# A change to a kernel

A Trainium2 kernel in Tile. Each change is traced through the code before it is run; then its result is given, and at the end why.

## The inputs

From the reference program:

~~~python
D_MODEL = 1024
BATCH = 1
SEQ = 1024
DEPTH = 2
HEAD_DIM = 64
D_ATTN = D_MODEL // 2
ATTN_HEADS = D_ATTN // HEAD_DIM
Q_BLOCK = 128
D_CONV = D_MODEL // 4
CONV_K = 3
D_POOL = D_MODEL // 4
POOL_WINDOWS = (2, 4, 8, 16)
POOL_GROUPS = len(POOL_WINDOWS)
POOL_GROUP_DIM = D_POOL // POOL_GROUPS
POOL_OUT_DIM = D_MODEL // POOL_GROUPS
N_BRANCHES = 3
D_FF = -(-8 * D_MODEL // (3 * 256)) * 256
EPS = 1e-6
IN_SIZES = (D_ATTN, D_ATTN, D_ATTN, ATTN_HEADS, D_CONV, D_CONV, D_CONV, D_POOL, N_BRANCHES * D_MODEL)
D_IN = sum(IN_SIZES)
IN_SPLITS = tuple(int(v) for v in np.cumsum(IN_SIZES)[:-1])
kernel_name = "fox_conv_pool_gated_hybrid"
_drawn_inputs = setup_inputs
def setup_inputs(seed: int = 0) -> dict:
    key = jax.random.key(seed)
    ks = jax.random.split(key, 16)
    nrm = lambda k, shape, fan_in: jax.random.normal(k, shape, jnp.float32) * (fan_in ** -0.5)
    return {
        "x": jax.random.normal(ks[0], (BATCH, SEQ, D_MODEL), jnp.float32),
        "norm_mix_g": 1.0 + 0.02 * jax.random.normal(ks[1], (DEPTH, D_MODEL), jnp.float32),
        "w_in": nrm(ks[2], (DEPTH, D_MODEL, D_IN), D_MODEL),
        "forget_b": jax.random.uniform(ks[3], (DEPTH, ATTN_HEADS), jnp.float32, 2.0, 5.0),
        "q_norm_g": 1.0 + 0.02 * jax.random.normal(ks[4], (DEPTH, HEAD_DIM), jnp.float32),
        "k_norm_g": 1.0 + 0.02 * jax.random.normal(ks[5], (DEPTH, HEAD_DIM), jnp.float32),
        "w_attn_out": nrm(ks[6], (DEPTH, D_ATTN, D_MODEL), D_ATTN),
        "conv_w": nrm(ks[7], (DEPTH, CONV_K, D_CONV), CONV_K),
        "w_conv_out": nrm(ks[8], (DEPTH, D_CONV, D_MODEL), D_CONV),
        "pool_w": nrm(ks[9], (DEPTH, POOL_GROUPS, POOL_GROUP_DIM, POOL_OUT_DIM), POOL_GROUP_DIM),
        "pool_scale": 1.0 + 0.1 * jax.random.normal(ks[10], (DEPTH, D_MODEL), jnp.float32),
        "w_o": nrm(ks[11], (DEPTH, D_MODEL, D_MODEL), D_MODEL),
        "norm_ffn_g": 1.0 + 0.02 * jax.random.normal(ks[12], (DEPTH, D_MODEL), jnp.float32),
        "w_ffn_in": nrm(ks[13], (DEPTH, D_MODEL, 2 * D_FF), D_MODEL),
        "w_ffn_out": nrm(ks[14], (DEPTH, D_FF, D_MODEL), D_FF),
    }
def setup_inputs(seed=0):
    import zlib
    import numpy as np
    out = dict(_drawn_inputs(seed))
    spreads = {}
    factors = {'q_norm_g': 8.0, 'k_norm_g': 8.0, 'norm_ffn_g': 3.173}
    for name, (base, spread) in spreads.items():
        noise = np.random.default_rng([zlib.crc32(name.encode()), seed]).standard_normal(out[name].shape)
        drawn = base * np.exp(spread * noise) if base else spread * noise
        out[name] = __import__('jax').numpy.asarray(drawn.astype(out[name].dtype))
    for name, factor in factors.items():
        out[name] = (out[name] * factor).astype(out[name].dtype)
    return out
~~~

## The kernel

This version passes the check below. Parts that the changes do not touch are left out, as marked.

~~~python
from collections import deque
from contextlib import ExitStack
import concourse.bass as bass
import concourse.tile as tile
from concourse import mybir
from concourse._compat import with_exitstack
from concourse.masks import make_identity
F32 = mybir.dt.float32
F32R = mybir.dt.float32r
AF = mybir.ActivationFunctionType
ALU = mybir.AluOpType
PSUM = bass.MemoryType.PSUM
DRAM = bass.MemoryType.DRAM
P = 128
S = 1024
D = 1024
KT = D // P
NH = 2
HN = S // NH
L = 2
HEADS = 8
HD = 64
PAIRS = HEADS // 2
DIN = 5640
OFF_Q, OFF_K, OFF_V, OFF_F = 0, 512, 1024, 1536
OFF_CX, OFF_CB, OFF_CC, OFF_PX, OFF_G = 1544, 1800, 2056, 2312, 2568
DFF = 2816
FB = DFF // P
EPS = 1e-6
NEG = -1.0e30
GROUPS = [(0, 2), (2, 5), (7, 5), (12, 5), (17, 5)]
OUT_COLS = {2: 4, 4: 2, 5: 1}
LOOK = 2
FINE = 4
QDEF = 5
# ... lines 36 to 41 stand in the diff
        self.fine = fine
        self.run = run
@with_exitstack
def trunk_kernel(ctx: ExitStack, tc: tile.TileContext, x, norm_mix_g, w_in, forget_b, q_norm_g, k_norm_g,
                 w_attn_out, conv_w, w_conv_out, pool_w, pool_scale, w_o, norm_ffn_g, w_ffn_in, w_ffn_out, out):
    nc = tc.nc
    V, A, G, T = nc.vector, nc.scalar, nc.gpsimd, nc.tensor
    const = ctx.enter_context(tc.tile_pool(name="const", bufs=1))
    dr = ctx.enter_context(tc.tile_pool(name="dr", bufs=1, space=DRAM))
    ps = ctx.enter_context(tc.tile_pool(name="ps", bufs=1, space=PSUM))
    idf = const.tile([P, P], F32, name="idf")
    make_identity(nc, idf)
    idr = const.tile([P, P], F32R, name="idr")
    V.tensor_copy(out=idr, in_=idf)
    cst = ExitStack()
    sp_ = cst.enter_context(tc.tile_pool(name="cst", bufs=1))
    stage = sp_.tile([P, P], F32, name="stage")
    maskr = const.tile([P, P], F32R, name="maskr")
    G.memset(stage, 0.0)
    G.affine_select(out=stage, in_=stage, pattern=[[-1, P]], compare_op=ALU.is_ge, fill=NEG, base=0,
                    channel_multiplier=1)
    V.tensor_copy(out=maskr, in_=stage)
    stage1 = sp_.tile([P, P], F32, name="stage1")
    G.memset(stage1, 1.0)
    ones = const.tile([P, P], F32R, name="ones")
    V.tensor_copy(out=ones, in_=stage1)
    stage2 = sp_.tile([P, P], F32, name="stage2")
    G.memset(stage2, 0.0)
    G.memset(stage2[0:64, 0:64], 1.0)
    G.memset(stage2[64:128, 64:128], 1.0)
    bones = const.tile([P, P], F32R, name="bones")
    V.tensor_copy(out=bones, in_=stage2)
    eps8 = const.tile([P, 1], F32, name="eps8")
    G.memset(eps8, EPS * D / P)
    def columns(src, n, name):
        t = const.tile([P, L, n], F32, name=name)
        nc.sync.dma_start(out=t, in_=src.rearrange("l (k p) -> p l k", p=P))
        return t
    gm = const.tile([P, L, KT], F32, name="gm")
    gf = const.tile([P, L, KT], F32, name="gf")
    psc = const.tile([P, L, KT], F32, name="psc")
    cw = const.tile([P, L, 3, 2], F32, name="cw")
# ... lines 84 to 108 stand in the diff
    xs = {}
    def xspill(m, n, src):
        t = dr.tile([P, HN], F32, tag=f"xs{m}{n}", name=f"xs{m}{n}")
        nc.sync.dma_start(out=t, in_=src)
        xs[m, n] = t
    plan = deque()
    loaded = deque()
    def load(spec, pool=None, tag="w", size=1024):
        pool, bufs = (wp, 3) if pool is None else (pool, 1)
        src, shape = spec[0:2]
        copies = spec[2] if len(spec) > 2 else 1
        cnt = shape[0] * shape[1]
        raw = wp.tile([P, 1024], F32, tag="wr", name="wr", bufs=2)
        rv = raw[:, 0:cnt]
        step_ = P // copies
        for c in range(copies):
# ... lines 125 to 134 stand in the diff
        rv = raw[:, 0:KT * HEADS].rearrange("p (a b) -> p a b", b=HEADS)
        nc.sync.dma_start(out=rv, in_=src)
# ... lines 137 to 144 stand in the diff
        for u in plan:
            if u in loaded_w:
                continue
            if pending and pending + len(u.specs) > LOOK:
                break
            loaded_w[u] = [load_f(s) if s[1] == "f" else load(s) for s in u.specs]
            pending += len(u.specs)
    loaded_w = {}
    current = [None]
    def step():
        while True:
            if current[0] is None:
                if not plan:
                    return False
                u = plan[0]
                if u not in loaded_w:
                    prefetch()
                w = loaded_w.pop(u)
# ... lines 163 to 172 left out
    def defer(fn, steps=3):
        later.append([steps, fn])
# ... lines 175 to 180 left out
    def drain():
        while step():
            pass
        while later:
            run_later(True)
    def wspec(src, rows, c0, cols):
        return (src[rows[0]:rows[1], c0:c0 + cols].rearrange("(k p) m -> p k m", p=P), ((rows[1] - rows[0]) // P, cols))
    wide_tags = ["d0", "d1", "d2", "pv", "qk", "pt", "qk", "pt"]
    dense_tags = [wide_tags]
    dense_at = [0]
    def dbank():
        tags = dense_tags[0]
        t = tags[dense_at[0] % len(tags)]
        dense_at[0] += 1
        return ps.tile([P, HN], F32, tag=t, name="dps", bufs=2 if t in ("qk", "pt") else 1)
    def mm3(dst, ws, rs, start=True, stop=True):
        n = len(ws)
        for k in range(n):
            (wh, wl), (rh, rl) = ws[k], rs[k]
            T.matmul(dst, lhsT=wh, rhs=rh, start=start and k == 0, stop=False)
            T.matmul(dst, lhsT=wh, rhs=rl, start=False, stop=False)
            T.matmul(dst, lhsT=wl, rhs=rh, start=False, stop=stop and k == n - 1)
# ... lines 203 to 214 stand in the diff
        return ys
    h = {}
    acc = {}
    def square_acc(pool, m, n, src):
        if m == 0:
            acc[n] = pool.tile([P, HN], F32, tag=f"acc{n}", name=f"acc{n}")
            A.activation(out=acc[n], in_=src, func=AF.Square)
        else:
            t = pool.tile([P, HN], F32, tag="sq", name="sq", bufs=2)
            A.activation(out=t, in_=src, func=AF.Square)
            (G if m < 6 else V).tensor_tensor(out=acc[n], in0=acc[n], in1=t, op=ALU.add)
# ... lines 226 to 240 stand in the diff
            hh = hp.tile([P, HN], F32R, tag=f"hh{k}{n}", name=f"hh{k}{n}")
            hl = hp.tile([P, HN], F32R, tag=f"hl{k}{n}", name=f"hl{k}{n}")
            hilo(hh, hl, hf, G if k % 2 else V)
            h[k, n] = (hh, hl)
            if spill:
                xspill(k, n, xt[k, n])
    def rhs_h(n):
        return [h[k, n] for k in range(KT)]
    def proj_unit(spec, evac, order=None):
        def run(w):
            wh, wl = w[0]
            for n in range(NH):
                b = dbank()
                rh = rhs_h(n)
                kf = KT // FINE
                for f in range(FINE):
                    mm3(b, [(wh[:, k, :], wl[:, k, :]) for k in range(f * kf, (f + 1) * kf)], rh[f * kf:(f + 1) * kf],
# ... lines 258 to 263 left out
    def merged_units(units):
        def run(w):
            gens, at = [], 0
            for u in units:
                gens.append(u.run(w[at:at + len(u.specs)]))
                at += len(u.specs)
            for n in range(NH):
                for u, g in zip(units, gens):
                    for _ in range(u.fine):
                        next(g)
                        yield
        return Unit([s for u in units for s in u.specs], run)
    stack = ExitStack()
    xp = stack.enter_context(tc.tile_pool(name="xp", bufs=1))
    def xtile(m, n):
        return xp.tile([P, HN], F32, tag=f"x{m}{n}", name=f"x{m}{n}")
    def first_weights(l):
        wn = w_in[l]
        u = Unit([wspec(wn, (0, D), c, P) for c in (OFF_Q, OFF_K)]
# ... lines 283 to 326 stand in the diff
        stack = ExitStack()
        ap = stack.enter_context(tc.tile_pool(name=f"ap{l}", bufs=1))
        dense_tags[0] = ["d0", "d1", "pv", "qk", "pt", "qk", "pt"]
        dense_at[0] = 0
        win = w_in[l]
        adr = {}
        tgate, spilled = {}, set()
        negc_dram = dr.tile([HEADS, S], F32, tag="negc", name="negc")
# ... lines 335 to 350 stand in the diff
            V.tensor_tensor(out=z, in0=z, in1=ln, op=ALU.add)
            V.tensor_tensor_scan(out=sp[:, cols], data0=z, data1=z,
                                 initial=0.0 if n == 0 else sp[:, n * HN - 1:n * HN], op0=ALU.add, op1=ALU.bypass)
            G.dma_start(out=negc_dram[:, cols], in_=sp[:, cols])
        def f_run(w):
            hv, _ = w[0]
            for n in range(NH):
                b = dbank()
                for k in range(KT):
                    T.matmul(b, lhsT=hv[:, k, :], rhs=h[k, n][0], start=k == 0, stop=False)
                    T.matmul(b, lhsT=hv[:, k, :], rhs=h[k, n][1], start=False, stop=k == KT - 1)
                f_evac(n, b)
                yield
        f_unit = Unit([(win[:, OFF_F:OFF_F + HEADS].rearrange("(k p) m -> p k m", p=P), "f")], f_run)
# ... lines 365 to 381 stand in the diff
                else:
                    sq = ap.tile([P, HN], F32, tag="t1", name="qsq")
# ... lines 384 to 393 stand in the diff
                    waiting.append(job)
                else:
                    jobs = [waiting.pop(), job]
                    defer(lambda: scale_qk(jobs), Q0DEF)
            return evac
# ... lines 399 to 405 stand in the diff
                if y is None:
                    y = ap.tile([P, HN], F32, tag="t2", name="ry")
                    t = ap.tile([P, HN], F32, tag="t1", name="rt")
# ... lines 409 to 415 stand in the diff
            cols = slice(n * HN, (n + 1) * HN)
            gcol = (gqs if which == "q" else gk)[:, l:l + 1]
            V.scalar_tensor_tensor(out=qf, in0=qf, scalar=gcol, in1=r, op0=ALU.mult, op1=ALU.mult)
            lo, hi = slice(0, HD), slice(HD, P)
            if which == "q":
                qa = ap.tile([P, HN], F32R, tag="qa", name="qa", bufs=3)
                qb = ap.tile([P, HN], F32R, tag="qb", name="qb", bufs=3)
                A.copy(out=qa[lo], in_=qf[lo])
                A.copy(out=qb[hi], in_=qf[hi])
                V.tensor_tensor(out=qa[hi], in0=qf[lo], in1=qa[lo].bitcast(F32), op=ALU.subtract)
                V.tensor_tensor(out=qb[lo], in0=qf[hi], in1=qb[hi].bitcast(F32), op=ALU.subtract)
                d["qa", n], d["qb", n] = qa, qb
            else:
                A.copy(out=d["ka"][lo, cols], in_=qf[lo])
                A.copy(out=d["kb"][hi, cols], in_=qf[hi])
                A.copy(out=d["ka"][hi, cols], in_=qf[lo])
                A.copy(out=d["kb"][lo, cols], in_=qf[hi])
                V.tensor_tensor(out=d["kl"][lo, cols], in0=qf[lo], in1=d["ka"][lo, cols].bitcast(F32),
                                op=ALU.subtract)
                V.tensor_tensor(out=d["kl"][hi, cols], in0=qf[hi], in1=d["kb"][hi, cols].bitcast(F32),
                                op=ALU.subtract)
        def v_evac(p):
            def evac(n, b):
                vf = ap.tile([P, HN], F32, tag="t0", name="vf", bufs=2)
                A.copy(out=vf, in_=b)
                defer(lambda: turn_v(p, n, vf), VDEF)
            return evac
        def turn_v(p, n, vf):
            d = heads[p]
            tb = ps.tile([P, HN], F32, tag="d2", name="vtp")
            for j in range(4):
                T.transpose(tb[:, j * P:(j + 1) * P], vf[:, j * P:(j + 1) * P], idf)
            tv = tb.rearrange("p (j e c) -> p j e c", j=4, e=2)
            for e, nm in enumerate(("va", "vb")):
                dv = d[nm].rearrange("p (j c) -> p j c", c=P)[:, n * 4:(n + 1) * 4, :]
                A.copy(out=dv[:, :, 0:HD], in_=tv[:, :, e, :])
                V.tensor_tensor(out=dv[:, :, HD:P], in0=tv[:, :, e, :], in1=dv[:, :, 0:HD].bitcast(F32),
                                op=ALU.subtract)
        def qkv_units(p):
            return [proj_unit(wspec(win, (0, D), OFF_Q + p * P, P), qk_evac(p, "q")),
                    proj_unit(wspec(win, (0, D), OFF_K + p * P, P), qk_evac(p, "k")),
                    proj_unit(wspec(win, (0, D), OFF_V + p * P, P), v_evac(p))]
        def gate_evac(br, m, pool, bufs, spill):
            def evac(n, b):
                t = pool().tile([P, HN], F32, tag="tg", name="tg", bufs=bufs)
                A.activation(out=t, in_=b, func=AF.Tanh, scale=0.5)
                if spill:
                    td = dr.tile([P, HN], F32, tag=f"td{br}{m}{n}", name="td")
                    G.dma_start(out=td, in_=t)
                    spilled.add((br, m, n))
# ... lines 466 to 468 left out
        def gate_unit(bm, pool=lambda: ap, bufs=1, spill=True):
            br, m = bm
            return proj_unit(wspec(win, (0, D), OFF_G + br * D + m * P, P), gate_evac(br, m, pool, bufs, spill))
# ... lines 472 to 474 left out
        def load_negc(p):
            for c in range(NH):
# ... lines 477 to 484 left out
        def scores(ch):
            p, i, e = ch
            d = heads[p]
            qs, kh = (d["qa", i // 4], d["ka"]) if e == 0 else (d["qb", i // 4], d["kb"])
            tb = slice(i % 4 * P, (i % 4 + 1) * P)
            er = slice(e * HD, (e + 1) * HD)
# ... lines 491 to 493 left out
            for c, c0, c1 in chunks(i):
                qk = ps.tile([P, HN], F32, tag="qk", name="qk", bufs=2)
                last = c1 == n_s
                T.matmul(qk[:, 0:c1 - c0], lhsT=qs[:, tb], rhs=kh[:, c0:c1], start=True, stop=False)
                T.matmul(qk[:, 0:c1 - c0], lhsT=qs[er, tb], rhs=d["kl"][er, c0:c1], start=False, stop=not last)
                if last:
                    T.matmul(qk[:, c1 - c0 - P:c1 - c0], lhsT=idr, rhs=maskr, start=False, stop=True)
                V.tensor_tensor_reduce(out=lg[:, c0:c1], in0=qk[:, 0:c1 - c0], in1=negc[p, e, c][:, 0:c1 - c0], scale=1.0,
                                       scalar=-3.0e38, op0=ALU.add, op1=ALU.max, accum_out=mx[:, c:c + 1])
            if n_s <= HN:
                V.tensor_scalar(out=mx[:, 2:3], in0=mx[:, 0:1], scalar1=-1.0, scalar2=None, op0=ALU.mult)
            else:
                V.tensor_scalar(out=mx[:, 2:3], in0=mx[:, 0:1], scalar1=mx[:, 1:2], scalar2=-1.0, op0=ALU.max,
                                op1=ALU.mult)
            A.activation(out=lg[:, 0:n_s], in_=lg[:, 0:n_s], func=AF.Exp, bias=mx[:, 2:3], accum_out=mx[:, 3:4])
            V.reciprocal(out=mx[:, 3:4], in_=mx[:, 3:4])
            V.tensor_scalar(out=lg[:, 0:n_s], in0=lg[:, 0:n_s], scalar1=mx[:, 3:4], scalar2=None, op0=ALU.mult)
            return lg
        def turn(ch, lg):
            p, i, e = ch
            res = []
            for c, c0, c1 in chunks(i):
                n = (c1 - c0) // P
                pt = ps.tile([P, HN], F32, tag="pt", name="pt", bufs=2)
                for j in range(n):
                    T.transpose(pt[:, j * P:(j + 1) * P], lg[:, c0 + j * P:c0 + (j + 1) * P], idf)
                pp = ap.tile([P, 4, 2, P], F32R, tag="pp", name="pp", bufs=3)
                src = pt[:, 0:n * P].rearrange("p (j t) -> p j t", t=P)
                A.copy(out=pp[:, 0:n, 0, :], in_=src)
                V.tensor_tensor(out=pp[:, 0:n, 1, :], in0=src, in1=pp[:, 0:n, 0, :].bitcast(F32), op=ALU.subtract)
                res.append(pp)
            return res
        def values(ch, pps):
            p, i, e = ch
            vs = heads[p]["va" if e == 0 else "vb"]
            if e == 0:
                pvs[p, i] = ps.tile([P, 2, 2, P], F32, tag="pv", name="pv")
            pv = pvs[p, i]
            for c, c0, c1 in chunks(i):
                for j in range(c0 // P, c1 // P):
                    T.matmul(pv[:, e], lhsT=vs[:, j * P:(j + 1) * P], rhs=pps[c][:, j - c0 // P], start=j == 0, stop=j == i)
# ... lines 535 to 537 left out
            if i % 4 == 0:
                afs[p, n] = ap.tile([P, HN], F32, tag="af", name="af")
            af = afs[p, n]
            tmp = ap.tile([HD, 2, 2, P], F32, tag="tmpv", name="tmpv")
            A.copy(out=tmp, in_=pv[HD:P])
            V.tensor_tensor(out=tmp, in0=pv[0:HD], in1=tmp, op=ALU.add)
            for ee in range(2):
                V.tensor_tensor(out=af[ee * HD:(ee + 1) * HD, i % 4 * P:(i % 4 + 1) * P], in0=tmp[:, ee, 0],
                                in1=tmp[:, ee, 1], op=ALU.add)
            if i % 4 == 3:
                at = ap.tile([P, 2, HN], F32R, tag="at", name="at")
                hilo(at[:, 0, :], at[:, 1, :], af)
                adr[p, n] = dr.tile([P, 2, HN], F32R, tag=f"ad{p}{n}", name="ad")
                G.dma_start(out=adr[p, n], in_=at)
        gates = deque((br, m) for br in range(3) for m in range(KT))
# ... lines 553 to 557 left out
        plan.append(u0[2])
        plan.extend(some_gates(GATES[0]))
        drain()
        dense_tags[0] = ["d0", "d1"]
# ... lines 562 to 597 left out
        dense_tags[0] = wide_tags
# ... lines 599 to 605 left out
        for n in range(NH):
            for p in range(PAIRS):
                t = bp.tile([P, 2, HN], F32R, tag=f"a{p}{n}", name="art")
                G.dma_start(out=t, in_=adr[p, n])
# ... lines 610 to 615 left out
        def cc_evac(c):
            def evac(n, b):
                if n == 0:
                    cc_t[c] = wide(0, "cc")
                A.copy(out=cc_t[c][:, n * HN:(n + 1) * HN], in_=b)
            return evac
        def cx_evac(c):
            def evac(n, b):
# ... lines 624 to 629 left out
                V.tensor_tensor(out=z[:, 2 + o:2 + o + HN], in0=b, in1=cc_t[c][:, o:o + HN], op=ALU.mult)
                V.tensor_scalar(out=cv, in0=z[:, o:o + HN], scalar1=cw[:, l, 0, c:c + 1], scalar2=None, op0=ALU.mult)
                for j in (1, 2):
                    V.scalar_tensor_tensor(out=cv, in0=z[:, o + j:o + j + HN], scalar=cw[:, l, j, c:c + 1], in1=cv,
                                           op0=ALU.mult, op1=ALU.add)
            return evac
        def cb_evac(c):
            def evac(n, b):
                cv = cv_t[c][:, n * HN:(n + 1) * HN]
                V.tensor_tensor(out=cv, in0=b, in1=cv, op=ALU.mult)
                uh = up_.tile([P, HN], F32R, tag=f"cuh{c}{n}", name="cuh")
                ul = up_.tile([P, HN], F32R, tag=f"cul{c}{n}", name="cul")
                hilo(uh, ul, cv)
# ... lines 643 to 645 left out
        def px_evac(c):
            def evac(n, b):
# ... lines 648 to 650 left out
                A.copy(out=px_t[c][:, PADW + n * HN:PADW + (n + 1) * HN], in_=b)
                if n == 1:
# ... lines 653 to 657 left out
                    def shift_add(dst, src, sh, rows=slice(0, P)):
                        V.tensor_tensor(out=dst[rows, PADW:], in0=src[rows, PADW:], in1=src[rows, PADW - sh:-sh],
                                        op=ALU.add)
                    up = slice(HD, P)
                    shift_add(sa, px, 1)
                    if c == 0:
                        shift_add(sb, sa, 2, up)
                        res = ((slice(0, HD), sa), (up, sb))
                    else:
# ... lines 667 to 669 left out
                        res = ((slice(0, HD), sa), (up, sb))
                    for rows, s in res:
                        V.tensor_tensor(out=s[rows, PADW:PADW + 16], in0=s[rows, PADW:PADW + 16],
                                        in1=icnt[rows, c, :], op=ALU.mult)
                        V.tensor_tensor(out=s[rows, PADW:PADW + 16], in0=s[rows, PADW:PADW + 16],
                                        in1=px[rows, PADW:PADW + 16], op=ALU.subtract)
                        V.scalar_tensor_tensor(out=s[rows, PADW + 16:], in0=s[rows, PADW + 16:],
                                               scalar=rw[rows, c:c + 1], in1=px[rows, PADW + 16:], op0=ALU.mult,
                                               op1=ALU.subtract)
                    for nn in range(NH):
                        sc = slice(PADW + nn * HN, PADW + (nn + 1) * HN)
                        for e, (rows, s) in enumerate(res):
                            t = up_.tile([P, HN], F32R, tag=f"pd{2 * c + e}{nn}", name="pd")
                            orows = up if e == 0 else slice(0, HD)
                            A.copy(out=t[rows], in_=s[rows, sc])
                            V.tensor_tensor(out=t[orows], in0=s[rows, sc], in1=t[rows].bitcast(F32), op=ALU.subtract)
                            pd[2 * c + e, nn] = t
            return evac
        for c in range(2):
            plan.append(proj_unit(wspec(win, (0, D), OFF_CC + c * P, P), cc_evac(c)))
            plan.append(proj_unit(wspec(win, (0, D), OFF_CX + c * P, P), cx_evac(c)))
            plan.append(proj_unit(wspec(win, (0, D), OFF_CB + c * P, P), cb_evac(c)))
            plan.append(proj_unit(wspec(win, (0, D), OFF_PX + c * P, P), px_evac(c)))
        drain()
        cstack.close()
        gp = stack.enter_context(tc.tile_pool(name=f"gp{l}", bufs=1))
# ... lines 696 to 706 left out
        def merge_unit(mm):
            specs = [wspec(w_attn_out[l], (0, 512), mm * 2 * P, 2 * P)]
            def run(w):
                wh, wl = w[0]
                if mm % 2 == 0:
                    mh = mm // 2
                    side["c"] = load(wspec(w_conv_out[l], (0, 256), mh * 4 * P, 4 * P), gp, "wc")
                    src = pool_w[l, 2 * mh:2 * mh + 2].rearrange("g c d -> c g d")
                    side["p"] = load((src, (2, 256), 2), gp, "wq", 512)
                (ch, cl), (qh, ql) = side["c"], side["p"]
                for m in (2 * mm, 2 * mm + 1):
                    g = m // 2
                    c2 = slice(m % 2 * P, (m % 2 + 1) * P)
                    c4 = slice(m % 4 * P, (m % 4 + 1) * P)
                    rows = slice((g % 2) * HD, (g % 2 + 1) * HD)
                    for n in range(NH):
                        ts = [get_t(br, m, n) for br in range(3)]
                        ba, bc, bq = dbank(), dbank(), dbank()
                        mm3(ba, [(wh[:, k, c2], wl[:, k, c2]) for k in range(PAIRS)], [a_rhs[k, n] for k in range(PAIRS)])
                        mm3(bc, [(ch[:, k, c4], cl[:, k, c4]) for k in range(2)], [cu[k, n] for k in range(2)])
                        T.matmul(bq, lhsT=qh[:, g % 2, c2], rhs=pd[g, n], start=True, stop=False)
                        T.matmul(bq, lhsT=ql[rows, g % 2, c2], rhs=pd[g, n][rows], start=False, stop=True)
                        sums = []
                        for t, b in zip(ts, (ba, bc, bq)):
                            r = gp.tile([P, HN], F32, tag="mt", name="mt", bufs=4)
                            V.scalar_tensor_tensor(out=r, in0=t, scalar=1.0, in1=b, op0=ALU.add, op1=ALU.mult)
                            sums.append(r)
                        s = sums[0]
                        V.tensor_tensor(out=s, in0=s, in1=sums[1], op=ALU.add)
                        V.scalar_tensor_tensor(out=s, in0=sums[2], scalar=psc[:, l, m:m + 1], in1=s, op0=ALU.mult,
                                               op1=ALU.add)
                        hi = hp.tile([P, HN], F32R, tag=f"hh{m}{n}", name="mgh")
                        lo = hp.tile([P, HN], F32R, tag=f"hl{m}{n}", name="mgl")
                        A.activation(out=hi, in_=s, func=AF.Copy, scale=0.5)
                        V.scalar_tensor_tensor(out=lo, in0=s, scalar=0.5, in1=hi.bitcast(F32), op0=ALU.mult,
                                               op1=ALU.subtract)
                        mg[m, n] = (hi, lo)
                        yield
            return Unit(specs, run)
        for mm in range(4):
            plan.append(merge_unit(mm))
        drain()
        stack.close()
# ... lines 750 to 771 stand in the diff
                V.tensor_tensor(out=xt[m, n], in0=b, in1=xo, op=ALU.add)
                square_acc(tp, m, n, xt[m, n])
                yield
            return Unit([wspec(w_o[l], (0, D), m * P, P)], run)
        wfi, wfo = w_ffn_in[l], w_ffn_out[l]
        act = {}
        sil = {}
        def gt_evac(j):
            def evac(n, b):
                sil[n] = tp.tile([P, HN], F32, tag="w0", name="sil", bufs=4)
                A.activation(out=sil[n], in_=b, func=AF.Silu)
                sil[j, n] = sil[n]
            return evac
        def up_evac(j):
            def evac(n, b):
                s = sil[j, n]
                V.tensor_tensor(out=s, in0=b, in1=s, op=ALU.mult)
                ah = tp.tile([P, HN], F32R, tag="ah", name="ah", bufs=12)
                al = tp.tile([P, HN], F32R, tag="al", name="al", bufs=12)
                hilo(ah, al, s)
                act[j, n] = (ah, al)
            return evac
        def ff_units(j):
            return [proj_unit(wspec(wfi, (0, D), j * P, P), gt_evac(j)),
                    proj_unit(wspec(wfi, (0, D), DFF + j * P, P), up_evac(j))]
        def ffo_unit(j0, nj, m0, nm, halves, last):
            def run(w):
                wh, wl = w[0]
                for n in halves:
                    for m in range(m0, m0 + nm):
                        b = dbank()
                        c = slice((m - m0) * P, (m - m0 + 1) * P)
                        mm3(b, [(wh[:, k, c], wl[:, k, c]) for k in range(nj)], [act[j0 + k, n] for k in range(nj)])
                        V.tensor_tensor(out=xt[m, n], in0=b, in1=xt[m, n], op=ALU.add)
                        if last and l < L - 1:
                            square_acc(tp, m, n, xt[m, n])
                        yield
            return Unit([wspec(wfo, (j0 * P, (j0 + nj) * P), m0 * P, nm * P)], run)
        for n in range(NH):
            for m in range(KT):
                plan.append(wo_unit(m, n))
        for m in range(KT):
            step()
        norm(tp, 0, xt, gf[:, l], False)
        for m in range(KT):
            step()
        norm(tp, 1, xt, gf[:, l], False)
        u0 = ff_units(0)
        u1 = ff_units(1)
        plan.append(merged_units([u0[0], u0[1], u1[0]]))
        plan.append(u1[1])
        for gi, (j0, nj) in enumerate(GROUPS):
            if gi + 1 < len(GROUPS):
                plan.extend(ff_units(GROUPS[gi + 1][0]))
                nm = OUT_COLS[nj]
                for m0 in range(0, KT, nm):
                    plan.append(ffo_unit(j0, nj, m0, nm, range(NH), False))
# ... lines 829 to 832 left out
        for n in range(NH):
            for m0 in range(0, KT, OUT_COLS[nj]):
                plan.append(ffo_unit(j0, nj, m0, OUT_COLS[nj], (n,), True))
        if l < L - 1:
            next_first = first_weights(l + 1)
        for n in range(NH):
            for m in range(KT):
                step()
                if l == L - 1 and m % 4 == 3:
                    for i in range(4):
                        ob = tp.tile([P, HN], F32, tag="w0", name="ob", bufs=4)
                        b = dbank()
                        for k in range(4):
                            T.transpose(b[:, k * P:(k + 1) * P], xt[m - 3 + k, n][:, i * P:(i + 1) * P], idf)
                        A.copy(out=ob, in_=b)
                        nc.sync.dma_start(out=out[0, (n * 4 + i) * P:(n * 4 + i + 1) * P, m // 4 * HN:(m // 4 + 1) * HN],
                                          in_=ob)
            if l < L - 1:
                norm(tp, n, xt, gm[:, l + 1], True)
    stack.close()
_INS = ["x", "norm_mix_g", "w_in", "forget_b", "q_norm_g", "k_norm_g", "w_attn_out", "conv_w", "w_conv_out", "pool_w",
        "pool_scale", "w_o", "norm_ffn_g", "w_ffn_in", "w_ffn_out"]
_OUTS = [((1, S, D), "float32")]
def kernel(**inputs):
# ... lines 857 to 863 left out
    for name in _INS:
        a = _np.ascontiguousarray(inputs[name])
        arrays[f"in_{name}_dram"] = a
        args.append(nc.dram_tensor(f"in_{name}_dram", a.shape, _mybir.dt.from_np(a.dtype), kind="ExternalInput").ap())
    for i, (shape, dtype) in enumerate(_OUTS):
        dt = _mybir.dt.from_np(_np.dtype(dtype))
        args.append(nc.dram_tensor(f"out_{i}_dram", shape, dt, kind="ExternalOutput").ap())
# ... lines 871 to 875 left out
~~~

## The check

Each version is built for the chip and then run in the instruction-level simulator with its race detector on. The run must end, and the outputs must be finite and agree with the reference within bounds. A version can fail by a data race, a semaphore race, a deadlock, NaN or inf, wrong values, a read of memory that it has not written, or a refusal by the build. The simulator fills memory that was never written with NaN and refuses most reads of bytes that still belong to an earlier tile. Tile gives a tile its slot at its first write; tiles of one tag take their slots in the order in which the code first writes them, while other ready work may be reordered; a deadlock over slots is found when the kernel is built. The race detector takes semaphore waits and drains, with what follows from them, as order. Queue order serves between TensorE's matmuls and transposes, except in the row-tile case below; on another engine it does not order a compute instruction's write after an earlier compute instruction's read, whatever the distance. It also counts as data races, when nothing orders them, two engines on one PSUM bank and 32-partition quadrant, reads included; two matmuls from different row tiles of one tiling mode into one bank and quadrant; and two Pool instructions in which different Q7 cores both read or both write the same 16 partitions, the cores being counted from each operand's start partition. A wait on an engine's compute instruction covers its earlier compute instructions. Most reads of SBUF or PSUM bytes last written under another tensor's name are refused, padding included.

## Change 1, to the kernel above

~~~diff
--- before.py
+++ after.py
@@ -36,6 +36,9 @@
 Q0DEF = 5
 VDEF = 4
 GATES = (2, 3, 3, 3, 4)
+XW = 3
+GW = 3
+WAT = 0
 class Unit:
     def __init__(self, specs, run, fine=1):
         self.specs = specs
@@ -84,25 +87,7 @@
     gq = const.tile([P, L], F32, name="gq")
     gk = const.tile([P, L], F32, name="gk")
     fb = const.tile([HEADS, L], F32, name="fb")
-    G.dma_start(out=gm, in_=norm_mix_g.rearrange("l (k p) -> p l k", p=P))
-    for e in range(2):
-        G.dma_start(out=gq[e * HD:(e + 1) * HD, :], in_=q_norm_g.rearrange("l p -> p l"))
-        G.dma_start(out=gk[e * HD:(e + 1) * HD, :], in_=k_norm_g.rearrange("l p -> p l"))
-    G.dma_start(out=fb, in_=forget_b.rearrange("l p -> p l"))
-    G.dma_start(out=gf, in_=norm_ffn_g.rearrange("l (k p) -> p l k", p=P))
-    G.dma_start(out=psc, in_=pool_scale.rearrange("l (k p) -> p l k", p=P))
-    for l in range(L):
-        G.dma_start(out=cw[:, l], in_=conv_w[l].rearrange("j (c p) -> p j c", p=P))
     gqs = const.tile([P, L], F32, name="gqs")
-    rw = const.tile([P, 2], F32, name="rw")
-    icnt = const.tile([P, 2, 16], F32, name="icnt")
-    for g in range(4):
-        w = 2 << g
-        rows = slice((g % 2) * HD, (g % 2 + 1) * HD)
-        G.memset(rw[rows, g // 2:g // 2 + 1], 1.0 / w)
-        G.memset(icnt[rows, g // 2, :], 1.0 / w)
-        for c in range(w - 1):
-            G.memset(icnt[rows, g // 2, c:c + 1], 1.0 / (c + 1))
     cst.close()
     wp = ctx.enter_context(tc.tile_pool(name="wp", bufs=4))
     hp = ctx.enter_context(tc.tile_pool(name="hp", bufs=1))
@@ -125,10 +110,18 @@
             nc.sync.dma_start(out=rv[c * step_:(c + 1) * step_].rearrange("p (a b) -> p a b", b=shape[-1]), in_=src)
         hi = pool.tile([P, size], F32R, tag=tag + "h", name=tag + "h", bufs=bufs)
         lo = pool.tile([P, size], F32R, tag=tag + "l", name=tag + "l", bufs=bufs)
-        A.copy(out=hi[:, 0:cnt], in_=rv)
-        V.tensor_tensor(out=lo[:, 0:cnt], in0=rv, in1=hi[:, 0:cnt].bitcast(F32), op=ALU.subtract)
+        def split():
+            A.copy(out=hi[:, 0:cnt], in_=rv)
+            V.tensor_tensor(out=lo[:, 0:cnt], in0=rv, in1=hi[:, 0:cnt].bitcast(F32), op=ALU.subtract)
+        splits.append(split)
+        if not hold[0]:
+            release()
         view = lambda t: t[:, 0:cnt].rearrange("p (a b) -> p a b", b=shape[-1])
         return view(hi), view(lo)
+    splits, hold = [], [False]
+    def release():
+        while splits:
+            splits.pop(0)()
     def load_f(spec):
         src, shape = spec
         raw = wp.tile([P, 1024], F32, tag="wr", name="wr", bufs=2)
@@ -137,8 +130,12 @@
         hi = wp.tile([P, 1024], F32R, tag="wh", name="wh", bufs=3)
         hv = hi.rearrange("p (a b) -> p a b", b=P)
         G.memset(hi.bitcast(F32), 0.0)
-        V.tensor_copy(out=hv[:, :, 0:HEADS], in_=rv)
-        V.tensor_tensor(out=hv[:, :, 32:32 + HEADS], in0=rv, in1=hv[:, :, 0:HEADS].bitcast(F32), op=ALU.subtract)
+        def split():
+            V.tensor_copy(out=hv[:, :, 0:HEADS], in_=rv)
+            V.tensor_tensor(out=hv[:, :, 32:32 + HEADS], in0=rv, in1=hv[:, :, 0:HEADS].bitcast(F32), op=ALU.subtract)
+        splits.append(split)
+        if not hold[0]:
+            release()
         return hv, None
     def prefetch():
         pending = sum(len(u.specs) for u in plan if u in loaded_w)
@@ -203,12 +200,24 @@
     def hilo(hi, lo, src, eng=V):
         A.copy(out=hi, in_=src)
         eng.tensor_tensor(out=lo, in0=src, in1=hi.bitcast(F32), op=ALU.subtract)
-    def rsqrt_rep(ys, ts, psums, inv_n):
-        for y, b in zip(ys, psums):
-            A.activation(out=y, in_=b, func=AF.Ln, scale=inv_n)
-        for y, t in zip(ys, ts):
-            A.activation(out=y, in_=y, func=AF.Exp, scale=-0.5)
-            A.activation(out=t, in_=y, func=AF.Square)
+    section = []
+    def table(name, after):
+        with tc.issue_after(after.ins):
+            with ExitStack() as order:
+                if section:
+                    order.enter_context(tc.issue_after(section.pop().ins))
+                return A.preload_act_table_set(name)
+    def rsqrt_rep(ys, ts, psums, inv_n, after=None):
+        with ExitStack() as order:
+            if after is not None:
+                order.enter_context(tc.issue_after(table("natural_log_exp_and_others", after).ins))
+            for y, b in zip(ys, psums):
+                A.activation(out=y, in_=b, func=AF.Ln, scale=inv_n)
+            for y, t in zip(ys, ts):
+                last = A.activation(out=y, in_=y, func=AF.Exp, scale=-0.5)
+                A.activation(out=t, in_=y, func=AF.Square)
+        if after is not None:
+            section.append(last)
         for y, t, b in zip(ys, ts, psums):
             V.scalar_tensor_tensor(out=t, in0=b, scalar=-0.5 * inv_n, in1=t, op0=ALU.mult, op1=ALU.mult)
             V.scalar_tensor_tensor(out=y, in0=t, scalar=1.5, in1=y, op0=ALU.add, op1=ALU.mult)
@@ -226,15 +235,15 @@
     def norm(pool, n, xt, g, spill):
         sh = pool.tile([P, HN], F32R, tag="sh", name="sh")
         sl = pool.tile([P, HN], F32R, tag="sl", name="sl")
-        A.activation(out=sh, in_=acc[n], func=AF.Identity, bias=eps8[:, 0:1])
+        after = A.activation(out=sh, in_=acc[n], func=AF.Identity, bias=eps8[:, 0:1])
         V.scalar_tensor_tensor(out=sl, in0=acc[n], scalar=eps8[:, 0:1], in1=sh.bitcast(F32), op0=ALU.add,
                                op1=ALU.subtract)
-        pss = dbank()
+        pss = ps.tile([P, HN], F32, tag="d2", name="npss")
         T.matmul(pss, lhsT=ones, rhs=sh, start=True, stop=False)
         T.matmul(pss, lhsT=ones, rhs=sl, start=False, stop=True)
         y = pool.tile([P, HN], F32, tag="ny", name="ny")
         t = pool.tile([P, HN], F32, tag="nt", name="nt")
-        r = rsqrt_rep([y], [t], [pss], 1.0 / D)[0]
+        r = rsqrt_rep([y], [t], [pss], 1.0 / D, after)[0]
         for k in range(KT):
             hf = pool.tile([P, HN], F32, tag="hf", name="hf", bufs=2)
             V.scalar_tensor_tensor(out=hf, in0=xt[k, n], scalar=g[:, k:k + 1], in1=r, op0=ALU.mult, op1=ALU.mult)
@@ -283,44 +292,92 @@
                  + [(wn[:, OFF_F:OFF_F + HEADS].rearrange("(k p) m -> p k m", p=P), "f")], None)
         plan.append(u)
         return u
+    mhalf = xp.tile([P, 1], F32, name="mhalf")
+    G.memset(mhalf, -0.5)
     xins = []
     for i in range(S // P):
         xins.append(xp.tile([P, D], F32, tag="xin", name="xin", bufs=8))
         nc.sync.dma_start(out=xins[i], in_=x[0, i * P:(i + 1) * P, :])
-        if i == 3:
+        if i == GW:
+            nc.sync.dma_start(out=gm, in_=norm_mix_g.rearrange("l (k p) -> p l k", p=P))
+        if i == XW:
             next_first = first_weights(0)
+            hold[0] = True
             prefetch()
-    warm = xp.tile([P, 1], F32, name="warm")
-    A.activation(out=warm, in_=eps8, func=AF.Ln)
-    for n in range(NH):
-        xin = xins[4 * n:4 * n + 4]
-        vs = xp.tile([P, 4], F32, tag="vs", name="vs", bufs=2)
-        ys = xp.tile([P, 4], F32, tag="ys", name="ys", bufs=2)
-        ts = xp.tile([P, 4], F32, tag="ts", name="ts", bufs=2)
-        for i in range(4):
+            hold[0] = False
+    for e in range(2):
+        nc.sync.dma_start(out=gq[e * HD:(e + 1) * HD, :], in_=q_norm_g.rearrange("l p -> p l"))
+        nc.sync.dma_start(out=gk[e * HD:(e + 1) * HD, :], in_=k_norm_g.rearrange("l p -> p l"))
+    nc.sync.dma_start(out=fb, in_=forget_b.rearrange("l p -> p l"))
+    nc.sync.dma_start(out=gf, in_=norm_ffn_g.rearrange("l (k p) -> p l k", p=P))
+    nc.sync.dma_start(out=psc, in_=pool_scale.rearrange("l (k p) -> p l k", p=P))
+    for l in range(L):
+        nc.sync.dma_start(out=cw[:, l], in_=conv_w[l].rearrange("j (c p) -> p j c", p=P))
+    xturned, diag = {}, {}
+    def turn_x(n):
+        dense_tags[0] = ["qk", "pt"]
+        xturned[n] = xp.tile([P, KT, HN], F32, tag=f"xt{n}", name="xt")
+        dgh = xp.tile([P, HN], F32R, tag="dgh", name="dgh", bufs=2)
+        dgl = xp.tile([P, HN], F32R, tag="dgl", name="dgl", bufs=2)
+        diag[n] = dgh, dgl
+        yss = []
+        for j in range(4):
+            xin = xins[4 * n + j]
+            cols = slice(j * P, (j + 1) * P)
+            vs = xp.tile([P, 1], F32, tag="vs", name="vs", bufs=4)
+            ys = xp.tile([P, 1], F32, tag="ys", name="ys", bufs=4)
             junk = xp.tile([P, D], F32, tag="junk", name="junk", bufs=2)
-            A.activation(out=junk, in_=xin[i], func=AF.Square, accum_out=vs[:, i:i + 1])
-        V.tensor_scalar(out=vs, in0=vs, scalar1=1.0 / D, scalar2=EPS, op0=ALU.mult, op1=ALU.add)
-        A.activation(out=ys, in_=vs, func=AF.Ln)
-        A.activation(out=ys, in_=ys, func=AF.Exp, scale=-0.5)
-        V.tensor_tensor(out=ts, in0=ys, in1=ys, op=ALU.mult)
-        V.scalar_tensor_tensor(out=ts, in0=vs, scalar=-0.5, in1=ts, op0=ALU.mult, op1=ALU.mult)
-        V.scalar_tensor_tensor(out=ys, in0=ts, scalar=1.5, in1=ys, op0=ALU.add, op1=ALU.mult)
-        for i in range(4):
-            V.tensor_scalar(out=xin[i], in0=xin[i], scalar1=ys[:, i:i + 1], scalar2=None, op0=ALU.mult)
-    for n in range(NH):
-        xin = xins[4 * n:4 * n + 4]
-        dense_tags[0] = ["d2", "pv", "qk", "pt", "qk", "pt"]
+            if n == 0:
+                V.tensor_tensor_reduce(out=junk, in0=xin, in1=xin, scale=1.0 / D, scalar=EPS, op0=ALU.mult, op1=ALU.add,
+                                       accum_out=vs)
+            else:
+                A.activation(out=junk, in_=xin, func=AF.Square, scale=D ** -0.5, accum_out=vs)
+                V.tensor_scalar(out=vs, in0=vs, scalar1=EPS, scalar2=None, op0=ALU.add)
+            G.tensor_tensor(out=ys, in0=vs, in1=mhalf, op=ALU.pow)
+            yss.append(ys)
+            for mh in range(2):
+                b = dbank()
+                for i in range(4):
+                    T.transpose(b[:, i * P:(i + 1) * P], xin[:, (4 * mh + i) * P:(4 * mh + i + 1) * P], idf)
+                A.copy(out=xturned[n][:, 4 * mh:4 * mh + 4, cols], in_=b.rearrange("p (m t) -> p m t", t=P))
+        for j, ys in enumerate(yss):
+            cols = slice(j * P, (j + 1) * P)
+            V.tensor_scalar(out=dgh[:, cols], in0=idf, scalar1=ys[:, 0:1], scalar2=None, op0=ALU.mult)
+            V.scalar_tensor_tensor(out=dgl[:, cols], in0=idf, scalar=ys[:, 0:1], in1=dgh[:, cols].bitcast(F32),
+                                   op0=ALU.mult, op1=ALU.subtract)
+    def first_norm(n):
+        dgh, dgl = diag[n]
+        rb = ps.tile([P, HN], F32, tag="d2", name="rb")
+        T.matmul(rb, lhsT=ones, rhs=dgh, start=True, stop=False)
+        T.matmul(rb, lhsT=ones, rhs=dgl, start=False, stop=True)
         for m in range(KT):
-            b = dbank()
-            for i in range(4):
-                T.transpose(b[:, i * P:(i + 1) * P], xin[i][:, m * P:(m + 1) * P], idf)
+            hf = xp.tile([P, HN], F32, tag="hf", name="hf", bufs=3)
+            V.scalar_tensor_tensor(out=hf, in0=xturned[n][:, m, :], scalar=gm[:, 0, m:m + 1], in1=rb, op0=ALU.mult,
+                                   op1=ALU.mult)
             hh = hp.tile([P, HN], F32R, tag=f"hh{m}{n}", name=f"hh{m}{n}")
             hl = hp.tile([P, HN], F32R, tag=f"hl{m}{n}", name=f"hl{m}{n}")
-            g = gm[:, 0, m:m + 1]
-            A.activation(out=hh, in_=b, func=AF.Identity, scale=g)
-            V.scalar_tensor_tensor(out=hl, in0=b, scalar=g, in1=hh.bitcast(F32), op0=ALU.mult, op1=ALU.subtract)
+            hilo(hh, hl, hf, G if m % 2 else V)
             h[m, n] = (hh, hl)
+            if n == 0 and m == WAT:
+                release()
+    def spill_turned(n):
+        for m in range(KT):
+            xspill(m, n, xturned[n][:, m, :])
+    turn_x(0)
+    first_norm(0)
+    spill_turned(0)
+    turn_x(1)
+    first_norm(1)
+    spill_turned(1)
+    rw = const.tile([P, 2], F32, name="rw")
+    icnt = const.tile([P, 2, 16], F32, name="icnt")
+    for g in range(4):
+        w = 2 << g
+        rows = slice((g % 2) * HD, (g % 2 + 1) * HD)
+        G.memset(rw[rows, g // 2:g // 2 + 1], 1.0 / w)
+        G.memset(icnt[rows, g // 2, :], 1.0 / w)
+        for c in range(w - 1):
+            G.memset(icnt[rows, g // 2, c:c + 1], 1.0 / (c + 1))
     V.tensor_scalar(out=gqs, in0=gq, scalar1=HD ** -0.5, scalar2=None, op0=ALU.mult)
     for l in range(L):
         stack.close()
@@ -335,16 +392,17 @@
         sp = ap.tile([P, 2, HN], F32, tag="at", name="sp").rearrange("p a b -> p (a b)")[0:HEADS]
         def f_evac(n, b):
             cols = slice(n * HN, (n + 1) * HN)
-            z = ap.tile([HEADS, HN], F32, tag="t0", name="z", bufs=2)
+            z = ap.tile([P, HN], F32, tag="af", name="z")[0:HEADS]
             e = ap.tile([HEADS, HN], F32, tag="t1", name="e")
             u = ap.tile([HEADS, HN], F32, tag="t2", name="u")
             ln = ap.tile([HEADS, HN], F32, tag="t3", name="ln")
             A.copy(out=z, in_=b[32:32 + HEADS, :])
             V.scalar_tensor_tensor(out=z, in0=b[0:HEADS, :], scalar=fb[:, l:l + 1], in1=z, op0=ALU.add, op1=ALU.add)
             V.scalar_tensor_tensor(out=e, in0=z, scalar=-1.0, in1=z, op0=ALU.mult, op1=ALU.min)
-            A.activation(out=e, in_=e, func=AF.Exp)
+            after = A.activation(out=e, in_=e, func=AF.Exp)
             V.tensor_scalar(out=u, in0=e, scalar1=1.0, scalar2=None, op0=ALU.add)
-            A.activation(out=ln, in_=u, func=AF.Ln)
+            with tc.issue_after(table("natural_log", after).ins):
+                section.append(A.activation(out=ln, in_=u, func=AF.Ln))
             V.scalar_tensor_tensor(out=u, in0=u, scalar=-1.0, in1=e, op0=ALU.add, op1=ALU.subtract)
             V.tensor_tensor(out=ln, in0=ln, in1=u, op=ALU.subtract)
             V.tensor_scalar(out=z, in0=z, scalar1=-1.0, scalar2=0.0, op0=ALU.mult, op1=ALU.max)
@@ -365,17 +423,18 @@
         heads = {}
         def pair_tiles(p):
             d = {}
-            for nm in ("ka", "kb", "kl", "va", "vb"):
+            for nm in ("va", "vb", "ka", "kb", "kl"):
                 d[nm] = ap.tile([P, S], F32R, tag=nm, name=f"{nm}{p}", bufs=2)
             heads[p] = d
         def qk_evac(p, which):
             def evac(n, b):
-                if which == "q" and n == 0:
-                    pair_tiles(p)
                 qf = ap.tile([P, HN], F32, tag="t0", name="qf", bufs=2)
                 A.copy(out=qf, in_=b)
                 if p == 0:
                     big = ap.tile([P, S], F32, tag="lg", name="qbig", bufs=3)
+                if which == "q" and n == 0:
+                    pair_tiles(p)
+                if p == 0:
                     pair = ap.tile([P, 4, 2, P], F32R, tag="pp", name="qpair", bufs=3).rearrange("p a b c -> p (a b c)")
                     sq, y, t = big[:, 0:HN], big[:, HN:S], big[:, 0:HN]
                     sh, sl = pair[:, 0:HN], pair[:, HN:S]
@@ -384,10 +443,10 @@
                     sh = ap.tile([P, HN], F32R, tag="t2", name="qsh")
                     sl = ap.tile([P, HN], F32R, tag="t3", name="qsl")
                     y = t = None
-                A.activation(out=sq, in_=b, func=AF.Square)
+                after = A.activation(out=sq, in_=b, func=AF.Square)
                 V.tensor_scalar(out=sh, in0=sq, scalar1=EPS, scalar2=None, op0=ALU.add)
                 V.scalar_tensor_tensor(out=sl, in0=sq, scalar=EPS, in1=sh.bitcast(F32), op0=ALU.add, op1=ALU.subtract)
-                job = (p, which, n, qf, sh, sl, y, t)
+                job = (p, which, n, qf, sh, sl, y, t, after)
                 if p > 0:
                     defer(lambda: scale_qk([job]), QDEF)
                 elif which == "q":
@@ -399,7 +458,7 @@
         waiting = []
         def scale_qk(jobs):
             psums, ys, ts = [], [], []
-            for (p, which, n, qf, sh, sl, y, t), tag in zip(jobs, ("d2", "pt")):
+            for (p, which, n, qf, sh, sl, y, t, after), tag in zip(jobs, ("d2", "pt")):
                 pss = ps.tile([P, HN], F32, tag=tag, name="pss", bufs=2 if tag == "pt" else 1)
                 T.matmul(pss, lhsT=bones, rhs=sh, start=True, stop=False)
                 T.matmul(pss, lhsT=bones, rhs=sl, start=False, stop=True)
@@ -409,7 +468,7 @@
                 psums.append(pss)
                 ys.append(y)
                 ts.append(t)
-            for job, r in zip(jobs, rsqrt_rep(ys, ts, psums, 1.0 / HD)):
+            for job, r in zip(jobs, rsqrt_rep(ys, ts, psums, 1.0 / HD, after if p == 0 else None)):
                 scale_one(*job[0:4], r)
         def scale_one(p, which, n, qf, r):
             d = heads[p]
@@ -750,22 +809,13 @@
         stack = ExitStack()
         xp = stack.enter_context(tc.tile_pool(name=f"xp{l}", bufs=1))
         tp = stack.enter_context(tc.tile_pool(name=f"tp{l}", bufs=1))
-        dense_tags[0] = ["d0", "d1", "d2", "pv", "pt", "pt"]
+        dense_tags[0] = ["d0", "d1", "qk", "pv", "pt", "qk", "pt"]
         xt = {}
         def wo_unit(m, n):
             def run(w):
                 wh, wl = w[0]
                 xo = tp.tile([P, HN], F32, tag="al", name="xo", bufs=12)
-                if l == 0:
-                    xb = tp.tile([P, 4, P], F32, tag="ah", name="xb", bufs=12)
-                    nc.sync.dma_start(out=xb, in_=x[0, n * HN:(n + 1) * HN, m * P:(m + 1) * P].rearrange(
-                        "(i p) d -> p i d", p=P))
-                    xb_ps = ps.tile([P, HN], F32, tag="qk", name="xb_ps", bufs=2)
-                    for i in range(4):
-                        T.transpose(xb_ps[:, i * P:(i + 1) * P], xb[:, i, :], idf)
-                    A.copy(out=xo, in_=xb_ps)
-                else:
-                    nc.sync.dma_start(out=xo, in_=xs[m, n])
+                nc.sync.dma_start(out=xo, in_=xs[m, n])
                 b = dbank()
                 mm3(b, [(wh[:, k, :], wl[:, k, :]) for k in range(KT)], [mg[k, n] for k in range(KT)])
                 xt[m, n] = xtile(m, n)
~~~

### Trace

1. The diff, in order.
- Constants `XW`, `GW`, `WAT`.
- The small-parameter DMAs move from the Pool queue to sync, later in the text. `rw` and `icnt` move after the first norms.
- `load` and `load_f` put their conversion into `split()`, held by `hold` and run by `release()` (tags `wr`, `wh`, `wl`).
- `table` and `rsqrt_rep(after)` add activation-table preloads and issue edges.
- `norm` takes PSUM tag `d2`.
- The input norm is rewritten: `xturned`, `dgh`, `dgl`, `mhalf`, Pool `pow`, `rb` in `d2`, DRAM spills `xs{m}{n}`.
- `f_evac` takes `z` from tag `af` and adds `natural_log` ordering.
- `pair_tiles` is reordered, and jobs carry `after`.
- `dense_tags` in the output phase changes, and `wo_unit` always reads `xs`.

2. Parameters. `gm` is loaded on sync at i=3, and its first reader is `first_norm(0)`. `gq` is loaded before `gqs`; `fb`, `gf`, `psc` and `cw` are read only inside the layer loop. Each is written in full under its own name: `gq` and `gk` in two 64-row halves, `cw` for l=0 and 1. `rw` and `icnt` are filled before the loop, over both halves and both columns (g=0..3). Their Pool memsets that overlap all share one start partition (0 or 64), so each partition keeps the same core.

3. Do held weights deadlock on `wr` (bufs=2)? The unit has three specs, so raw Q, raw K and raw f are requested while the Q split comes later in the code. Raw f's DMA needs raw Q's release. That release needs the Q split at m=0 of `first_norm(0)`. What that split needs is `A.copy(out=hi[:, 0:cnt], in_=rv)` on raw Q and the subtract after it, behind f's `G.memset(hi.bitcast(F32), 0.0)`, which is first in tag `wh` and needs no DMA, plus at most the ACT and vector work ahead of them. That work needs xins 0 to 3 and `gm`, all issued before the weights. Even if raw f blocks the sync queue, xins 4 to 7 behind it are needed only by `turn_x(1)`. No cycle exists, and other ready work may pass the slotless DMA.

4. `wh` has three slots. In the code, f's `G.memset(hi.bitcast(F32), 0.0)` is now the first write, followed by Q and K at release: three tiles, three slots. `wl` takes two of three. Each `split` closes over that call's own locals, so there is no late-binding error. `splits` and `hold` exist before the first call, and `release()` empties the list in load order. Both halves are written before the first unit reads them. Later loads have `hold[0]` False and split at once.

5. The statistics, n=0. `tensor_tensor_reduce` with scale 1/D, initial EPS, mult and add gives sum(x²)/D + EPS, consistent with the form in `scores`. For n=1, Square with scale D^-0.5 accumulates the mean, then EPS is added. `G.tensor_tensor(... op=ALU.pow)` takes [P,1] SBUF operands; `mhalf` was memset to -0.5. The result is the inverse root. No PSUM operand is on Pool. The Trainium skill does not say whether Pool implements pow; the operand shapes and memories are admissible.

6. Slots there: `vs` and `ys` have 4 buffers. `yss` holds four `ys` until the second loop of the same call, then n=1 reuses them after the n=0 readers. A fifth live tile would block, but there is none. `junk` alternates. `dbank` alternates `qk` and `pt`, two banks each, and each bank is evacuated by one `A.copy`. With `d0`, `d1`, `d2` and `pv`, that is 8 banks.

7. Layout. For j and mh, the transpose of `xin[:, (4*mh+i)*P...]` puts feature block m=4mh+i on partitions with tokens in columns. The copy lands it at `[:, 4mh:4mh+4, j*P:(j+1)*P]`. Over j=0..3, mh=0..1, all 8×512 elements are written. The inputs are raw x, no longer scaled in place.

8. Broadcast. `dgh[:, cols]` is idf·ys, a diagonal of token scales; `ones` as lhsT sums over partitions, so rb[q, t] = ys[t] on every q. `dgl` adds the rounding remainder. Both are written over all four 128-column blocks. The matmul outputs 512 fp32, one bank, with start=True then stop=True. `hf = xturned·gm·rb` has only one PSUM tensor input. `hilo` then writes `hh` and `hl`; its Pool form reads only SBUF. This equals x·g·rstd.

9. Spills. `xs[m, n]` now holds raw x transposed, exactly the residual that the removed `xb` transpose built for l=0. The layer-end `norm(..., True)` writes the same DRAM tag again, from an `xt` that was computed from the wo reads of the first. Layer 1 reads the new entries from the dict. All 16 keys exist.

10. Space in the first phase: `xin` 32 KiB, `junk` 8, `xturned` 32, `dgh` and `dgl` 8, `hf` 6, so 86. `wp` is 32, `hp` 64, const about 3. Total near 185 KiB against about 208.

11. `table`. Every edge runs to an instruction traced earlier: `after` and the popped section end. Ln and Exp follow the preload. The edges point backwards in code order, so they cannot form a cycle among themselves. Could they meet a slot wait that points forward? The only such wait is raw f's of step 3, among the waits traced above, finished long before the first preload. In `scale_qk`, `after` and `p` after the loop are the last job's; for p==0 both jobs have p==0. `scale_one(*job[0:4], r)` still gets its four fields. The set with both exp and ln is named in the skill's "ScalarE: Activation LUTs"; the name `natural_log` is not, so its acceptance rests on the builder.

12. `z` under `af` is `[P, HN]` sliced to 8 rows and fully written by `A.copy` before use. The n=0 tile ends at the scan, then n=1 takes the slot; later `af` tiles write all 128 rows and 512 columns before `hilo`. `pair_tiles` only calls `tile()`, so its position affects no first-write order.

13. `d2` in `norm`: the output phase list drops `d2`, and its `qk` and `pt` keep bufs=2 through `dbank`. The removed `xb_ps` was the only other user of `qk` there. `pss` is read by Ln and one vector op, then released; nothing traced between needs `d2`.

14. Weighing. No data fault or cycle was found. The riskiest new wait is raw f on `wr`, closed by `release()` at `m == WAT`, which depends only on earlier DMAs. Residual risk is in the build: Pool `pow` and the table preload name. The forecast is a pass.

Verdict before the run: it passes the check (chance of passing: 83 in 100).

### Result

The version passed the check.

## Why change 1 passed

A near version deadlocked:

~~~text
DeadlockException: Deadlock detected!
Tile z_593 (needed by I-597, InstTensorCopy from kernel.py::399) is waiting for a slot of tag 't0' of pool 'ap0' (bufs=2); all of that tag's slots are held by qf_532, qf_569.
Tile dps_745 (needed by I-746, InstMatmult from kernel.py::197) is waiting for a slot of tag 'pt' of pool 'ps' (bufs=2); all of that tag's slots are held by dps_673, pss_632.
Tile wr_1006 (needed by I-1007, InstDMACopy from kernel.py::110) is waiting for a slot of tag 'wr' (without tag= or offset=, a tile's tag is its name) of pool 'wp' (bufs=2); all of that tag's slots are held by wr_1000, wr_994.
[cut]
~~~

From that version to this one:

~~~diff
--- before.py
+++ after.py
@@ -239,5 +239,5 @@
         V.scalar_tensor_tensor(out=sl, in0=acc[n], scalar=eps8[:, 0:1], in1=sh.bitcast(F32), op0=ALU.add,
                                op1=ALU.subtract)
-        pss = dbank()
+        pss = ps.tile([P, HN], F32, tag="d2", name="npss")
         T.matmul(pss, lhsT=ones, rhs=sh, start=True, stop=False)
         T.matmul(pss, lhsT=ones, rhs=sl, start=False, stop=True)
@@ -393,5 +393,5 @@
         def f_evac(n, b):
             cols = slice(n * HN, (n + 1) * HN)
-            z = ap.tile([HEADS, HN], F32, tag="t0", name="z", bufs=2)
+            z = ap.tile([P, HN], F32, tag="af", name="z")[0:HEADS]
             e = ap.tile([HEADS, HN], F32, tag="t1", name="e")
             u = ap.tile([HEADS, HN], F32, tag="t2", name="u")
@@ -810,5 +810,5 @@
         xp = stack.enter_context(tc.tile_pool(name=f"xp{l}", bufs=1))
         tp = stack.enter_context(tc.tile_pool(name=f"tp{l}", bufs=1))
-        dense_tags[0] = ["d0", "d1", "d2", "pv", "pt", "pt"]
+        dense_tags[0] = ["d0", "d1", "qk", "pv", "pt", "qk", "pt"]
         xt = {}
         def wo_unit(m, n):
~~~

The fragile place is the first write of `z` in `f_evac`. Pair 0's `qf` tiles use tag `t0` with `bufs=2` and are released only by `scale_one`, inside a deferred `scale_qk`. This version takes `z` from `af`: `z = ap.tile([P, HN], F32, tag="af", name="z")[0:HEADS]`.

With `z` in `t0`, the message has `z_593` waiting on `qf_532` and `qf_569`, likely pair 0's first Q and K tiles. The change's new ordering then closes the circle. `section.append(A.activation(out=ln, in_=u, func=AF.Ln))` records the forget gate's Ln. The next `table("natural_log_exp_and_others", after)` puts its preload behind it through `section.pop()`, and the Ln and Exp in `rsqrt_rep` come behind that preload. So the `qf` release waits for the gate's Ln, the gate's Ln waits for `z`, and `z` waits for `qf`.

`pss_632` still holding a `pt` slot fits a stalled `scale_qk`; the `dps_745` and `wr_1006` waits are likely consequences. The kernel before the change also had `z` in `t0`, but lacked these `section` edges, so `scale_qk` could run ahead of the gate. The rule is Tile's slot rule plus the code's `issue_after` edges; the message shows the slots, and the full circle is read from the code. Moving `z` alone was not run.

The trace in hindsight. The forecast was right. Step 11 came nearest: it asked whether the edges "meet a slot wait that points forward", but answered "The only such wait is raw f's" without testing `t0` or the deferred `scale_qk`. Step 12 checked the bytes and lifetime of `z` in `af`, which is sound, but never why `t0` would fail. So the pass was forecast without closing the main risk. The 86 and about 185 KiB sums and the 8 banks recount correctly. The merging of the first Q, K and forget units and the deferral loop are left out, so the exact interleaving rests on the message. The result settles for this build and simulator the doubts over Pool `pow` and the name `natural_log`; it shows nothing about a chip.

To carry over. When a change adds issue-order edges between activation sections, follow each edge together with the tile slots: check that no instruction ahead in the order first writes a tile whose slot is freed only by deferred work behind it.
